# A change to a kernel

A Trainium2 kernel in Tile for eight cores. Each change is traced through the code before it is run; then its result is given, and at the end why.

## The inputs

From the reference program:

~~~python
D_MODEL = 1024
BATCH = 1
SEQ = 2048
DEPTH = 1
D_MIX = D_MODEL
GROUP_W = D_MIX // 4
HEAD_DIM = 64
SC_WIDTH = GROUP_W
SC_KERNEL = 3
CF_WIDTH = GROUP_W
CF_KERNEL = 31
POOL_WIDTH = GROUP_W
POOL_WINDOWS = (2, 4, 8, 16)
POOL_GROUPS = len(POOL_WINDOWS)
POOL_GW = POOL_WIDTH // POOL_GROUPS
NSA_HEADS = GROUP_W // HEAD_DIM
NSA_KV_DIM = HEAD_DIM
CMP_BLOCK = 32
CMP_STRIDE = 16
CMP_HIDDEN = 256
SLC_BLOCK = 64
SLC_TOPN = 16
WIN = 512
Q_BLOCK = 128
ROPE_THETA = 10000.0
N_EXPERTS = 16
N_GROUPS = 4
EXPERTS_PER_GROUP = N_EXPERTS // N_GROUPS
TOPK_GROUP = 1
TOP_K = 2
D_EXPERT = 512
MOE_BLOCK = 256
DN_ALPHA = (2 * DEPTH) ** 0.25
DN_BETA = (8 * DEPTH) ** -0.25
LN_EPS = 1e-5
NEG = -1e30
FORCE = 1e4
IN_WIDTH = sum(IN_SIZES)
kernel_name = "hymba_style_conv_pool_nsa_moe_deepnorm"
~~~

The reference program's inputs, by name, type and shape, before any split over the cores:

~~~text
x: bfloat16 [1, 2048, 1024]
w_in: bfloat16 [1, 1024, 2188]
conv_a_w: bfloat16 [1, 3, 256]
conv_b_w: bfloat16 [1, 31, 256]
conv_b_b: bfloat16 [1, 256]
cf_ln_g: bfloat16 [1, 256]
cf_ln_b: bfloat16 [1, 256]
pool_w: bfloat16 [1, 4, 64, 64]
pool_scale: bfloat16 [1, 256]
cmp_pe_k: bfloat16 [1, 32, 64]
cmp_pe_v: bfloat16 [1, 32, 64]
cmp_k_w1: bfloat16 [1, 2048, 256]
cmp_k_w2: bfloat16 [1, 256, 64]
cmp_v_w1: bfloat16 [1, 2048, 256]
cmp_v_w2: bfloat16 [1, 256, 64]
w_out: bfloat16 [1, 1024, 1024]
ln1_g: bfloat16 [1, 1024]
ln1_b: bfloat16 [1, 1024]
ln2_g: bfloat16 [1, 1024]
ln2_b: bfloat16 [1, 1024]
router_w: bfloat16 [1024, 16]
router_bias: bfloat16 [16]
moe_w_gate: bfloat16 [1, 16, 1024, 512]
moe_w_up: bfloat16 [1, 16, 1024, 512]
moe_w_down: bfloat16 [1, 16, 512, 1024]
~~~

## The kernel

This version passes the check below. Parts that the changes do not touch are left out, as marked.

~~~python
import numpy as np
import ml_dtypes
import concourse.bass as bass
import concourse.tile as tile
from concourse import mybir
BF = mybir.dt.bfloat16
F32 = mybir.dt.float32
I32 = mybir.dt.int32
F16 = mybir.dt.float16
ALU = mybir.AluOpType
ACTF = mybir.ActivationFunctionType
AX = mybir.AxisListType
GROUPS = [list(range(8))]
NEG = -1.0e30
ALPHA = 2.0 ** 0.25
EPS = 1e-5
USC = 1.0 / 64
NI = 6
BIG = float(2 ** 20)
CAP = 128.0 * NI
DBG = None
def input_shard_spec():
    return {}
def _tables():
# ... lines 25 to 37 left out
    iota = np.tile(ar(128)[None, :], (128, 1))
# ... lines 39 to 53 left out
    for c in range(8):
# ... lines 55 to 67 left out
        A = np.ones((128, 2, 32)); Bt = np.zeros((128, 2, 32)); bef = np.zeros((128, 2, 32))
# ... lines 69 to 98 left out
    per = np.concatenate([per, np.tile(iv[:, None, :], (1, 128, 1)).astype(np.float32)], 2)
# ... lines 100 to 112 left out
def kernel(tc, ins, outs):
    nc = tc.nc
    out = outs[0]
    V, S, G, T, Y = nc.vector, nc.scalar, nc.gpsimd, nc.tensor, nc.sync
# ... lines 117 to 123 left out
    x1all = nc.dram_tensor("x1all", [2048, 1024], BF)
    ysend = nc.dram_tensor("ysend", [2176, 1024], BF)
    yrecv = [nc.dram_tensor("yrecv%d" % j, [1024, 1024], BF) for j in range(2)]
    P = tc.sbuf_pool(name="pers", bufs=1)
    PS = tc.psum_pool(name="ps", bufs=1)
    with P as pp, PS as ps:
        def mm_t(name="mm"):
            return ps.tile([128, 512], F32, name=name, tag="mm", bufs=2)
        def at_t(name="at"):
            return ps.tile([128, 512], F32, name=name, tag="at", bufs=2)
        def tp_t(name="tp"):
            return ps.tile([128, 1024], BF, name=name, tag="tp", bufs=2)
        def pt(shape, dt, name):
            return pp.tile(shape, dt, name=name)
# ... lines 138 to 145 left out
        def pct(shape, dt, name):
            return pcp.tile(shape, dt, name=name)
        def p1t(shape, dt, name):
            return p1.tile(shape, dt, name=name)
        def p2t(shape, dt, name):
            return p2.tile(shape, dt, name=name)
        def wt(shape, dt, name, bufs=2):
            return wp.tile(shape, dt, name=name, bufs=bufs)
        def behind(op, other, why="order on the engine"):
            tc.add_manual_dep(op.ins, other.ins.name, mybir.DependencyInfo(mybir.DependencyClass.NoSync, mybir.DependencyReason.SCHED_ONLY), reason=why)
# ... lines 156 to 166 left out
        NPER = per.shape[2]
# ... lines 168 to 185 left out
        def cut(n):
            nonlocal o
            r = pr[:, o:o + n]
            o += n
            return r
# ... lines 191 to 205 left out
        def load_win(a, b):
            w_ = pct([128, 8, b - a], BF, "win%d" % a)
            last_win[0] = Y.dma_start(out=w_[:], in_=wsrc[:, :, a:b])
            chunks[(a, b)] = w_
        def win(k, a, b):
            for (lo, hi), w_ in chunks.items():
                if lo <= a and b <= hi:
                    return w_[:, k, a - lo:b - lo]
# ... lines 214 to 228 left out
        KA = p1t([128, 16, 128], BF, "KA")
        KW = p1t([128, 2, 5, 128], BF, "KW")
        KD = p1t([128, 2, 128], BF, "KD")
# ... lines 232 to 240 left out
        def late_loads():
            load_win(0, 768)
            ld = [Y.dma_start(out=wout[:], in_=ins["w_out"][0].rearrange("(k p) f -> p k f", p=128))]
            for i, nm in enumerate(("ln1_g", "ln1_b")):
                ld.append(Y.dma_start(out=lnv[:, i, :], in_=ins[nm][0].partition_broadcast(128)))
            ld.append(Y.dma_start(out=rw[:], in_=ins["router_w"][:, :].rearrange("(k p) e -> p k e", p=128)))
            ld.append(Y.dma_start(out=rb[:], in_=ins["router_bias"][:].partition_broadcast(128)))
            return ld + [last_win[0]]
# ... lines 249 to 260 left out
        V.tensor_scalar(out=xT[:, :, 0, 0:32], in0=th4[:, :, 0, :], scalar1=hmask, scalar2=None, op0=ALU.mult)
        V.tensor_copy(out=xT[:, :, 1, 0:32], in_=th4[:, :, 1, :])
# ... lines 263 to 266 left out
        V.tensor_copy(out=smT[:], in_=t[:, 0:136].rearrange("p (c k) -> p c k", c=2)[:, :, 0:67])
        peT = smT[:, 0, 35:67]
        pace = [None]
        def proj(ps_ap, lhs, halo):
            for k in range(8):
                mm = T.matmul(ps_ap, lhsT=lhs(k), rhs=(xT[:, k, :, :] if halo else xT[:, k, :, 32:160]), start=(k == 0), stop=(k == 7))
                if pace[0] is not None:
                    behind(mm, pace[0], "in step with the maxima")
        wks = pct([128, 8, 2, 64], BF, "wks")
        V.tensor_copy(out=wks[:], in_=chunks[(1792, 2188)][:, :, 128:384].rearrange("p k (a b) -> p k a b", b=128)[:, :, :, 0:64])
        mkv = p1t([128, 544], BF, "mkv")
        V.memset(mkv[:, 0:264], 0.0)
        mk = mkv[:, 0:264].rearrange("p (j t) -> p j t", t=132)[:, :, 0:128]
        pk = mm_t()
        proj(pk[:, 0:320], lambda k: win(k, 1792, 1920), True)
        kcT = pct([128, 2, 160], BF, "kcT")
        V.tensor_copy(out=kcT[:], in_=pk[:, 0:320].rearrange("p (j t) -> p j t", j=2))
# ... lines 284 to 291 left out
        V.tensor_tensor(out=t1[:], in0=ksw[:], in1=cosT, op=ALU.mult)
        V.tensor_tensor(out=t2[:], in0=pr2[:, 0:256], in1=sinT, op=ALU.mult)
        V.tensor_tensor(out=mk, in0=t1[:].rearrange("p (j t) -> p j t", j=2), in1=t2[:].rearrange("p (j t) -> p j t", j=2), op=ALU.add)
        gts = p1t([128, 2, 12], F32, "gts")
        mv = mkv[:, 264:528].rearrange("p (j f) -> p j f", j=2)
        for j in range(2):
            pv = mm_t()
# ... lines 299 to 303 left out
            S.activation(out=gts[:, j, :], in_=pv[:, 128:140], func=ACTF.Tanh, scale=0.5)
        V.memset(mkv[:, 264:528].rearrange("p (a b) -> p a b", b=66)[:, :, 64:66], 1.0)
        V.tensor_scalar(out=gts[:], in0=gts[:], scalar1=0.5, scalar2=0.5, op0=ALU.mult, op1=ALU.add)
        V.tensor_copy(out=KD[0:64], in_=mk[0:64])
        V.tensor_copy(out=KW[64:128, :, 4, :], in_=mk[64:128])
        blkT = pct([128, 32, 16], BF, "blkT")
        for j in range(2):
            for a in range(2):
                V.tensor_tensor(out=blkT[:, a * 16:(a + 1) * 16, j * 8:(j + 1) * 8],
                                in0=kcT[:, j, 16 + 16 * a:144 + 16 * a].rearrange("p (i b) -> p b i", b=16),
                                in1=peT[:, a * 16:(a + 1) * 16].unsqueeze(2).to_broadcast([128, 16, 8]), op=ALU.add)
        hidT = pct([128, 2, 2, 16], BF, "hidT")
        for kv in range(2):
# ... lines 317 to 325 left out
        for kv in range(2):
            for m in range(2):
                T.matmul(pc[kv * 64:kv * 64 + 64, 0:16], lhsT=cw2[:, kv, m, :], rhs=hidT[:, kv, m, :], start=(m == 0), stop=(m == 1))
        mkvw = V.tensor_scalar(out=mkv[:, 528:544], in0=pc[:, 0:16], scalar1=0.5, scalar2=None, op0=ALU.mult)
        dg = pct([128, 2, 34, 128], BF, "dg")
        def taps(ks, eng, after=None):
            for k in ks:
                for c in range(2):
                    sc2 = 1.0 if k < 3 else 0.5 / USC
                    tp = eng.tensor_scalar(out=dg[:, c, k, :], in0=ident, scalar1=smT[:, c, k:k + 1], scalar2=sc2, op0=ALU.mult, op1=ALU.mult)
                    if after is not None:
                        tc.add_manual_dep(tp.ins, after.ins.name, mybir.DependencyInfo(mybir.DependencyClass.Sync, mybir.DependencyReason.DATA), reason="behind the kv columns")
        akv = p1t([128, 8, 544], BF, "akv")
        with tc.collective(replica_groups=GROUPS, shared_outs=[akv[:]], sems=1) as cc:
            (recv,) = cc.sems
            inc = cc.remote_dma_broadcast_einops(akv[:], mkv[:], remote_sem=recv, repeat="R p f -> S p R f")
            for ld in late_loads():
                tc.add_manual_dep(ld.ins, cc.last_trigger.ins.name, mybir.DependencyInfo(mybir.DependencyClass.Sync, mybir.DependencyReason.DATA), reason="after the kv send")
# ... lines 344 to 348 left out
        QN = p1t([64, 2, 4, 128], BF, "QN")
        QS = p1t([128, 2, 4, 128], BF, "QS")
        QW = p1t([128, 2, 4, 128], BF, "QW")
# ... lines 352 to 354 left out
        for hp in range(2):
# ... lines 356 to 365 left out
            for hh in range(2):
# ... lines 367 to 370 left out
                S.copy(out=QN[:, :, h, :], in_=r3(qn[src, :]))
        yT = p1t([128, 10, 2, 128], BF, "yT")
        def w1t(shape, dt, name, bufs=2):
            return w1.tile(shape, dt, name=name, bufs=bufs)
        kcn = p1t([128, 128], BF, "kcn")
        V.tensor_copy(out=kcn[:, 0:64].rearrange("p (r i) -> p r i", i=8), in_=akv[:, :, 528:536])
# ... lines 377 to 381 left out
        V.tensor_copy(out=vcn[:], in_=t[:, 64:128])
        VW = p1t([128, 2, 4, 66], BF, "VW")
        avf = akv[:].rearrange("p r f -> p (r f)")
        def reg(eng, i, hi):
            return eng.value_load(ivt[0:1, i:i + 1], min_val=0, max_val=hi)
        KMAX = 7 * 544 + 132
# ... lines 388 to 397 left out
        VS = p1t([128, 15, 66], BF, "VS")
        for st in range(15):
            G.tensor_copy(out=VS[:, st, :], in_=avf[:, bass.ds(gs[st] + 264, 66)])
        jr = [reg(T, 15 + st, 1) for st in range(7)]
        ydT = yT
        att = {}
        u2 = pct([128, 2, 2, 160], F16, "u2")
# ... lines 405 to 413 left out
        def conv(j):
# ... lines 415 to 418 left out
            for c in range(2):
                for k in range(31):
                    tp = T.matmul(pb[:, c * 128:(c + 1) * 128], lhsT=u2[:, c, j, k + 2:k + 130], rhs=dg[:, c, 3 + k, :], start=False, stop=(c == 1 and k == 30), skip_group_check=True)
                    tc.add_manual_dep(tp.ins, pace[0].ins.name, mybir.DependencyInfo(mybir.DependencyClass.NoSync, mybir.DependencyReason.SCHED_ONLY), reason="in step with the maxima")
# ... lines 423 to 443 left out
            for a in range(4):
                T.transpose(t[:, a * 128:(a + 1) * 128], yb[:, a // 2, (a % 2) * 128:(a % 2) * 128 + 128], ident)
            V.tensor_copy(out=yT[:, 2:4, j, :], in_=t[:, 0:256].rearrange("p (c t) -> p c t", c=2))
            S.copy(out=yT[:, 8:10, j, :], in_=t[:, 256:512].rearrange("p (c t) -> p c t", c=2))
        dds = []
        def pooling():
# ... lines 450 to 473 left out
        def pool_mix():
            for c in range(2):
                dd = dds[c]
                py = mm_t()
                T.matmul(py[:, 0:256], lhsT=pw[:, c, :], rhs=dd[:].rearrange("p j t -> p (j t)"), start=True, stop=True)
                S.activation(out=yT[:, 4 + c].rearrange("p j t -> p (j t)"), in_=py[:, 0:256], func=ACTF.Copy, scale=smT[:, c, 34:35])
                yield
        def short_conv():
            for c in range(2):
# ... lines 483 to 498 left out
                for k in range(3):
                    T.matmul(pcv[:, 0:256], lhsT=dg[:, c, k, :], rhs=ua[:, :, 30 + k:158 + k], start=(k == 0), stop=(k == 2))
                V.tensor_tensor(out=yT[:, c].rearrange("p j t -> p (j t)"), in0=ab[:], in1=pcv[:, 0:256], op=ALU.mult)
                yield
        def fillers():
            yield from pooling()
            yield from conv(0)
            yield from pool_mix()
            yield from short_conv()
            yield from conv(1)
        filler = fillers()
        def fill(at):
            pace[0] = at
            next(filler, None)
        acc2 = ps.tile([128, 2, 512], F32, name="acc2", tag="acc2", bufs=1)
        def att_cmp(j):
            psc = acc2[:, j]
            T.matmul(psc, lhsT=ident, rhs=cmk[:, j, :].unsqueeze(1).to_broadcast([128, 4, 128]), start=True, stop=False, skip_group_check=True)
            for h in range(4):
                T.matmul(psc[:, h * 128:(h + 1) * 128], lhsT=QN[:, j, h, :], rhs=kcn[0:64, :], start=False, stop=(h == 3), skip_group_check=True)
# ... lines 519 to 561 left out
            V.tensor_tensor(out=fc[:], in0=rc[:], in1=g3[:, :, 0], op=ALU.mult)
            V.tensor_tensor(out=yd[:], in0=poc[:, 0:256].rearrange("p (h d) -> p h d", h=4), in1=fc[:].unsqueeze(2).to_broadcast([128, 4, 64]), op=ALU.mult)
            att[j] = (yd, g3, selb)
        MS = p1t([128, 4, 15, 2], F32, "MS")
        def qsel(st, rows):
            return QS[rows, 1] if st >= 7 else QS[rows, bass.ds(jr[st], 1)].rearrange("p o h t -> p (o h) t")
        def pass1(steps):
            for st in steps:
                pq = at_t()
                for h in range(4):
                    mmk = T.matmul(pq[:, h * 128:(h + 1) * 128], lhsT=qsel(st, slice(0, 128))[:, h, :], rhs=KA[:, st, :], start=True, stop=True)
                V.tensor_reduce(out=MS[:, :, st, :], in_=pq[:].rearrange("p (h b t) -> p h b t", h=4, t=64), axis=AX.X, op=ALU.max)
                fill(mmk)
        sel1 = p1t([128, 46], F32, "sel1")
        V.memset(sel1[:, 0:16], NEG)
        def att_max(j):
# ... lines 578 to 590 left out
            for w_ in range(2):
                pq = at_t()
                T.matmul(pq[:], lhsT=ident, rhs=tri.unsqueeze(1).to_broadcast([128, 4, 128]), start=True, stop=False, skip_group_check=True)
                for h in range(4):
                    if w_ == 0:
# ... lines 596 to 600 left out
            tmp = w1t([128, 4, 30], F32, "mtmp", 2)
            V.tensor_tensor(out=tmp[:, :, 0:2 * ns], in0=MS[:, :, 0:ns, :].rearrange("p h s b -> p h (s b)"), in1=selb[:, 0:2 * ns].unsqueeze(1).to_broadcast([128, 4, 2 * ns]), op=ALU.add)
            mx = w1t([128, 2, 4], F32, "mx", 2)
            V.tensor_reduce(out=mx[:, 0, :], in_=tmp[:, :, 0:2 * ns], axis=AX.X, op=ALU.max)
            tmpw = w1t([128, 4, 4], F32, "mtmpw", 2)
            V.tensor_tensor(out=tmpw[:], in0=Mw[:], in1=twv[:, j, :].unsqueeze(1).to_broadcast([128, 4, 4]), op=ALU.add)
            V.tensor_reduce(out=mx[:, 1, :], in_=tmpw[:], axis=AX.X, op=ALU.max)
            V.tensor_tensor(out=mx[:], in0=mx[:], in1=Md[:], op=ALU.max)
            V.tensor_scalar(out=mx[:], in0=mx[:], scalar1=-1.0, scalar2=None, op0=ALU.mult)
            AUG = w1t([128, 4, 128], BF, "AUG", 2)
            G.memset(AUG[:], 0.0)
            V.tensor_tensor(out=AUG[:, :, 0:4], in0=twv[:, j, :].unsqueeze(1).to_broadcast([128, 4, 4]), in1=mx[:, 1, :].unsqueeze(2).to_broadcast([128, 4, 4]), op=ALU.add)
            V.tensor_copy(out=AUG[:, :, 4], in_=mx[:, 1, :])
            V.tensor_tensor(out=AUG[:, :, 64:64 + 2 * ns], in0=selb[:, 0:2 * ns].unsqueeze(1).to_broadcast([128, 4, 2 * ns]), in1=mx[:, 0, :].unsqueeze(2).to_broadcast([128, 4, 2 * ns]), op=ALU.add)
            V.tensor_copy(out=AUG[:, :, 96], in_=mx[:, 0, :])
            t = tp_t()
# ... lines 617 to 620 left out
        def scores(lhs, rhs, mask, v, acc, first, last):
            pq = at_t()
            T.matmul(pq[:], lhsT=lhs, rhs=rhs, start=True, stop=mask is None, skip_group_check=True)
            if mask is not None:
                T.matmul(pq[:], lhsT=ident, rhs=mask.unsqueeze(1).to_broadcast([128, 4, 128]), start=False, stop=True, skip_group_check=True)
            pe = w1t([128, 512], BF, "pe", 4)
            S.activation(out=pe[:], in_=pq[:], func=ACTF.Exp)
            for h in range(4):
                T.matmul(acc[:, h * 65:(h + 1) * 65], lhsT=pe[:, h * 128:(h + 1) * 128], rhs=v,
                         start=(first and h == 0), stop=last, skip_group_check=True)
        def settle(j, acc, w_):
# ... lines 632 to 636 left out
            yt = w1t([128, 4, 64], F32, "yt")
            V.tensor_tensor(out=yt[:], in0=a3[:, :, 0:64], in1=rs[:].unsqueeze(2).to_broadcast([128, 4, 64]), op=ALU.mult)
            if w_ == 1:
                G.tensor_tensor(out=yd[:], in0=yd[:], in1=yt[:], op=ALU.add)
# ... lines 641 to 644 left out
            for c in range(2):
                T.transpose(t[:, c * 128:(c + 1) * 128], ydb[:, c * 128:(c + 1) * 128], ident)
            V.tensor_copy(out=yT[:, 6:8, j, :], in_=t[:, 0:256].rearrange("p (c t) -> p c t", c=2))
        def window(j):
            acc = mm_t()
            Q = QW[:, j].rearrange("p h t -> p (h t)")
            for b in range(5):
                scores(KW[:, j, b, :], Q, wtriT if b == 0 else triT if b == 4 else None,
                       VW[:, j, b, 0:65] if b < 4 else mv[:, j, 66:131], acc, b == 0, b == 4)
            settle(j, acc, 1)
        def own_block(j):
            scores(KD[:, j, :], QS[:, j].rearrange("p h t -> p (h t)"), triT, mv[:, j, 0:65], acc2[:, j], True, False)
        def blocks(steps):
            for st in steps:
                ac = acc2[:, 1] if st >= 7 else acc2[:, bass.ds(jr[st], 1)].rearrange("p o f -> p (o f)")
                scores(KA[:, st, :], qsel(st, slice(0, 128)).rearrange("p h t -> p (h t)"), None, VS[:, st, 0:65], ac, False, st in (6, 14))
# ... lines 661 to 674 left out
        def p_e(shape, dt, name):
            return pep.tile(shape, dt, name=name)
# ... lines 677 to 679 left out
        def load_expert(dst, w_, eid):
            res = []
            for t_, nm in zip(dst, ("moe_w_gate", "moe_w_up", "moe_w_down")):
                res.append(Y.dma_start(out=t_[:, w_], in_=ins[nm][0, bass.ds(eid, 1), :, :].rearrange("o (k p) f -> p (o k) f", p=128)))
            return res
        tab = pt([128, 16, 2], F32, "tab")
        G.tensor_copy(out=tab[:, :, 0], in_=iota16)
        G.tensor_copy(out=tab[:, :, 1], in_=ms[:, 16:17].to_broadcast([128, 16]))
        zt = pt([128, 512], BF, "zt")
        G.memset(zt[:], 0.0)
# ... lines 690 to 695 left out
        for b in range(2):
            loads.append(Y.dma_start(out=ysend[:, b * 512:(b + 1) * 512].rearrange("(a p) f -> p a f", p=128), in_=zt[:].unsqueeze(1).to_broadcast([128, 17, 512])))
        for ld in loads:
            tc.add_manual_dep(ld.ins, wkv.ins.name, mybir.DependencyInfo(mybir.DependencyClass.Sync, mybir.DependencyReason.DATA), reason="after kv gather")
        x1 = pt([128, 2, 1024], BF, "x1")
        gate = pt([128, 2, 16], F32, "gate")
        def layer_norm(z, gi, dst):
            st = wt([128, 2, 6], F32, "st")
# ... lines 704 to 716 left out
        V.tensor_scalar(out=rbh[:], in0=rb[:], scalar1=0.5, scalar2=None, op0=ALU.add)
        def mix(pz, j, ks, start, stop):
            for c in range(2):
                for i, k in enumerate(ks):
                    T.matmul(pz[c][:], lhsT=yT[:, k, j, :], rhs=wout[:, k if k < 8 else k - 6, c * 512:(c + 1) * 512],
                             start=(start and i == 0), stop=(stop and i == len(ks) - 1), skip_group_check=True)
        def outmix_a(j):
            pz = [mm_t() for c in range(2)]
            for a in range(2):
                for c in range(2):
                    T.matmul(pz[c][:], lhsT=(alh, all_)[a], rhs=xo[:, j, c * 512:(c + 1) * 512], start=(a == 0), stop=False, skip_group_check=True)
            mix(pz, j, (2, 3, 8, 9, 4, 5, 0, 1), False, False)
            return pz
        def outmix(j, pz):
            z = w1t([128, 1024], F32, "z", 1)
            x1l = w1t([128, 1024], BF, "x1l", 1)
            st = w1t([128, 2, 6], F32, "st")
            mix(pz, j, (6, 7), False, True)
            H = [slice(c * 512, (c + 1) * 512) for c in range(2)]
            for c in range(2):
                V.bn_stats(out=st[:, c, :], in_=pz[c][:])
            ag = w1t([128, 2], F32, "ag")
            V.bn_aggr(out=ag[:], in_=st[:])
            r = w1t([128, 2], F32, "lnr")
            V.tensor_scalar(out=r[:, 0:1], in0=ag[:, 1:2], scalar1=EPS, scalar2=None, op0=ALU.add)
            G.tensor_tensor(out=r[:, 0:1], in0=r[:, 0:1], in1=mhalf, op=ALU.pow)
            for c in range(2):
                V.scalar_tensor_tensor(out=z[:, H[c]], in0=pz[c][:], scalar=ag[:, 0:1], in1=lnv[:, 0, H[c]], op0=ALU.subtract, op1=ALU.mult)
            pl = pz[0]
            x1T = w1t([128, 2, 8, 128], BF, "x1T", 1)
            for c in range(2):
                V.scalar_tensor_tensor(out=z[:, H[c]], in0=z[:, H[c]], scalar=r[:, 0:1], in1=lnv[:, 1, H[c]], op0=ALU.mult, op1=ALU.add)
                S.copy(out=x1[:, j, H[c]], in_=z[:, H[c]])
                V.tensor_tensor(out=x1l[:, H[c]], in0=z[:, H[c]], in1=x1[:, j, H[c]], op=ALU.subtract)
                t = tp_t()
                for a, src in enumerate((x1[:, j, H[c]], x1l[:, H[c]])):
                    for k in range(4):
                        T.transpose(t[:, a * 512 + k * 128:a * 512 + (k + 1) * 128], src[:, k * 128:(k + 1) * 128], ident)
                    (V.tensor_copy if a else S.copy)(out=x1T[:, a, c * 4:c * 4 + 4].rearrange("p k t -> p (k t)"), in_=t[:, a * 512:(a + 1) * 512])
                    for k in range(4):
                        T.matmul(pl[:, 0:16], lhsT=x1T[:, a, c * 4 + k, :], rhs=rw[:, c * 4 + k, :], start=(k == 0 and a == 0 and c == 0), stop=(k == 3 and a == 1 and c == 1))
            th = w1t([128, 16], F32, "rth")
            S.activation(out=th[:], in_=pl[:, 0:16], func=ACTF.Tanh, scale=0.5)
            bi_ = w1t([128, 24], F32, "bia")
            V.scalar_tensor_tensor(out=bi_[:, 0:16], in0=th[:], scalar=0.5, in1=rbh[:], op0=ALU.mult, op1=ALU.add)
            aff = w1t([128, 16], F32, "aff")
            V.tensor_scalar(out=aff[:], in0=th[:], scalar1=0.5, scalar2=0.5, op0=ALU.mult, op1=ALU.add)
            b4 = bi_[:, 0:16].rearrange("p (g e) -> p g e", e=4)
            hi_ = w1t([128, 4, 2], F32, "hi_")
            lo_ = w1t([128, 4, 2], F32, "lo_")
            V.tensor_tensor(out=hi_[:], in0=b4[:, :, 0:4:2], in1=b4[:, :, 1:4:2], op=ALU.max)
            V.tensor_tensor(out=lo_[:], in0=b4[:, :, 0:4:2], in1=b4[:, :, 1:4:2], op=ALU.add)
            gs = w1t([128, 16], F32, "gs")
            g8 = w1t([128, 8], F32, "g8")
            V.memset(gs[:, 4:16], -3.0e30)
            V.tensor_tensor(out=gs[:, 0:4], in0=hi_[:, :, 0], in1=hi_[:, :, 1], op=ALU.add)
            V.tensor_tensor(out=lo_[:, :, 0], in0=lo_[:, :, 0], in1=lo_[:, :, 1], op=ALU.max)
            V.memset(g8[:, 1:8], -3.0e30)
            V.tensor_tensor(out=gs[:, 0:4], in0=gs[:, 0:4], in1=lo_[:, :, 0], op=ALU.max)
            V.memset(bi_[:, 16:24], -3.0e30)
            V.tensor_reduce(out=g8[:, 0:1], in_=gs[:, 0:4], axis=AX.X, op=ALU.max)
            V.match_replace(out=gs[:], in_to_replace=g8[:], in_values=gs[:], imm_value=-2.0e38)
            V.tensor_scalar(out=gs[:, 0:4], in0=gs[:, 0:4], scalar1=-2.0e38, scalar2=-1.0e30, op0=ALU.not_equal, op1=ALU.mult)
            V.tensor_tensor(out=b4, in0=b4, in1=gs[:, 0:4].unsqueeze(2).to_broadcast([128, 4, 4]), op=ALU.add)
            e8 = w1t([128, 8], F32, "e8")
            V.max(out=e8[:], in_=bi_[:])
            V.memset(e8[:, 2:8], -3.0e30)
            bj = w1t([128, 24], F32, "bj")
            V.match_replace(out=bj[:], in_to_replace=e8[:], in_values=bi_[:], imm_value=-2.0e38)
            wsum = w1t([128, 1], F32, "wsum")
            V.scalar_tensor_tensor(out=aff[:], in0=bj[:, 0:16], scalar=-2.0e38, in1=aff[:], op0=ALU.is_equal, op1=ALU.mult, accum_out=wsum[:])
            V.reciprocal(out=wsum[:], in_=wsum[:])
            V.tensor_scalar(out=gate[:, j, :], in0=aff[:], scalar1=wsum[:], scalar2=None, op0=ALU.mult)
        agate = pt([128, 2, 8, 16], F32, "agate")
        def exchange(j):
            with tc.collective(replica_groups=GROUPS, shared_outs=[agate[:, j], x1all[j * 1024:(j + 1) * 1024, :]], sems=2) as cc:
                r0, r1 = cc.sems
                dst = x1all[j * 1024:(j + 1) * 1024, :]
                i1 = cc.remote_dma_broadcast_einops(dst.rearrange("(R p) f -> p R f", R=8), x1[:, j, :], remote_sem=r1, repeat="R p f -> S p R f")
                i0 = cc.remote_dma_broadcast_einops(agate[:, j], gate[:, j, :], remote_sem=r0, repeat="R p e -> S p R e")
                cc.wait_inc(r0, i0, acquire=[agate[:, j]])
                cc.wait_inc(r1, i1, acquire=[dst])
        window(0)
        window(1)
        own_block(0)
        own_block(1)
        blocks(range(7))
        settle(0, acc2[:, 0], 0)
        mixed = outmix_a(0)
        outmix(0, mixed)
        exchange(0)
        blocks(range(7, 15))
        settle(1, acc2[:, 1], 0)
        mixed = outmix_a(1)
        outmix(1, mixed)
        exchange(1)
        if DBG:
            DBG("yT", yT[:]); DBG("mkv", mkv[:]); DBG("x1", x1[:]); DBG("gate", gate[:])
        w1_cm.__exit__(None, None, None)
        p1_cm.__exit__(None, None, None)
        p2_cm = tc.sbuf_pool(name="ph2", bufs=1, side="right", reuse_waits="tile")
        p2 = p2_cm.__enter__()
        wp_cm = tc.sbuf_pool(name="work2", bufs=2, side="right", reuse_waits="tile")
        wp = wp_cm.__enter__()
        agp = agate[:].rearrange("p j r e -> p (j r) e").rearrange("p t e -> p e t")
        mem = p2t([128, 16, 16], BF, "mem")
        V.tensor_scalar(out=mem[:], in0=agp, scalar1=0.0, scalar2=None, op0=ALU.is_gt)
        memb = p2t([128, 16, 16], BF, "memb")
        V.tensor_scalar(out=memb[:], in0=agp, scalar1=0.0, scalar2=BIG, op0=ALU.is_gt, op1=ALU.mult)
        on16 = p2t([128, 256], F32, "on16")
        V.memset(on16[:], 1.0)
        pm_ = mm_t()
        memf = mem[:].rearrange("p e t -> p (e t)")
        T.matmul(pm_[:, 256:512], lhsT=ones, rhs=memf, start=True, stop=True)
        T.matmul(pm_[:, 0:256], lhsT=ustr, rhs=memf, start=True, stop=False)
        T.matmul(pm_[:, 0:256], lhsT=ident, rhs=memb[:].rearrange("p e t -> p (e t)"), start=False, stop=True)
        cum = p2t([128, 16, 16], F32, "cum")
        V.tensor_tensor_scan(out=cum[:].rearrange("p e t -> p (e t)"), data0=on16[:], data1=pm_[:, 256:512], initial=0.0, op0=ALU.mult, op1=ALU.add)
        se = p2t([128, 17], F32, "se")
        V.memset(se[:, 0:1], 0.0)
        V.tensor_copy(out=se[:, 1:17], in_=cum[:, :, 15])
        nti = p2t([128, 16], I32, "nti")
        V.scalar_tensor_tensor(out=nti[:], in0=se[:, 1:17], scalar=127.0, in1=se[:, 0:16], op0=ALU.add, op1=ALU.subtract)
        V.tensor_scalar(out=nti[:], in0=nti[:], scalar1=-128, scalar2=None, op0=ALU.bitwise_and)
        ntf = p2t([128, 8, 2], F32, "ntf")
        V.tensor_copy(out=ntf[:].rearrange("p c e -> p (c e)"), in_=nti[:])
        base = p2t([128, 8, 2], F32, "base")
        V.memset(base[:], 0.0)
        V.tensor_copy(out=base[:, :, 1], in_=ntf[:, :, 0])
        st8 = p2t([128, 5, 8], F32, "st8")
        keep, spc, sic, nte, fst = [st8[:, i, :] for i in range(5)]
        own = p2t([128, 8], F32, "own")
        exc = p2t([128, 8], F32, "exc")
        spare = p2t([128, 8], F32, "spare")
        xic = p2t([128, 8], F32, "xic")
        V.tensor_copy(out=nte, in_=ntf[:, :, 0])
        V.tensor_tensor(out=own[:], in0=ntf[:, :, 0], in1=ntf[:, :, 1], op=ALU.add)
        V.tensor_scalar(out=keep, in0=own[:], scalar1=CAP, scalar2=None, op0=ALU.min)
        V.tensor_scalar(out=fst, in0=keep, scalar1=256.0, scalar2=None, op0=ALU.max)
        V.tensor_tensor(out=exc[:], in0=own[:], in1=keep, op=ALU.subtract)
        V.tensor_scalar(out=spare[:], in0=fst, scalar1=-1.0, scalar2=CAP, op0=ALU.mult, op1=ALU.add)
        V.tensor_tensor_scan(out=xic[:], data0=on16[:, 0:8], data1=exc[:], initial=0.0, op0=ALU.mult, op1=ALU.add)
        V.tensor_tensor_scan(out=sic, data0=on16[:, 0:8], data1=spare[:], initial=0.0, op0=ALU.mult, op1=ALU.add)
        V.tensor_tensor(out=spc, in0=sic, in1=spare[:], op=ALU.subtract)
        xs = p2t([128, 8], F32, "xs")
        V.tensor_tensor(out=xs[:], in0=xic[:], in1=exc[:], op=ALU.subtract)
        me = p2t([128, 5, 1], F32, "me")
        V.tensor_copy(out=me[:], in_=st8[:, :, bass.ds(vpid, 1)])
        kp_, sp_, si_, ne_, fs_ = [me[:, i, :] for i in range(5)]
        Qa = p2t([128, 16, 16], F32, "Qa")
        R = p2t([128, 16, 16], F32, "R")
        fl = lambda ap: ap.rearrange("p e t -> p (e t)")
        bc = lambda ap: ap.unsqueeze(2).to_broadcast([128, 16, 16])
        V.tensor_tensor(out=fl(Qa[:]), in0=pm_[:, 0:256], in1=fl(cum[:]), op=ALU.add)
        bs = p2t([128, 16], F32, "bs")
        V.tensor_tensor(out=bs[:], in0=base[:].rearrange("p c e -> p (c e)"), in1=se[:, 0:16], op=ALU.subtract)
        km1 = p2t([128, 1], F32, "km1")
        V.scalar_tensor_tensor(out=km1[:], in0=fs_, scalar=1.0, in1=sp_, op0=ALU.add, op1=ALU.subtract)
        xs2 = xs[:].unsqueeze(2).to_broadcast([128, 8, 2])
        rk = p2t([128, 8, 2], F32, "rk")
        V.tensor_scalar(out=rk[:], in0=xs2, scalar1=km1[:], scalar2=-CAP - BIG, op0=ALU.add, op1=ALU.add)
        rkf = rk[:].rearrange("p c e -> p (c e)")
        V.tensor_tensor(out=rkf, in0=rkf, in1=bs[:], op=ALU.add)
        lob = p2t([128, 8, 2], F32, "lob")
        V.tensor_scalar(out=lob[:], in0=xs2, scalar1=sp_, scalar2=km1[:], op0=ALU.max, op1=ALU.add)
        code = p2t([128, 16, 16], F32, "code")
        V.tensor_tensor(out=R[:], in0=Qa[:], in1=bc(rkf), op=ALU.add)
        V.tensor_tensor(out=code[:], in0=R[:], in1=bc(lob[:].rearrange("p c e -> p (c e)")), op=ALU.is_ge)
        V.tensor_tensor(out=code[:], in0=code[:], in1=R[:], op=ALU.mult)
        qw = p2t([128, 2, 16], F32, "qw")
        bw = p2t([128, 2], F32, "bw")
        V.tensor_scalar(out=bw[:], in0=bs[:, bass.ds(vpid * 2, 2)], scalar1=1.0 - BIG, scalar2=None, op0=ALU.add)
        V.tensor_tensor(out=qw[:], in0=Qa[:, bass.ds(vpid * 2, 2), :], in1=bw[:].unsqueeze(2).to_broadcast([128, 2, 16]), op=ALU.add)
        V.scalar_tensor_tensor(out=qw[:], in0=qw[:], scalar=CAP, in1=qw[:], op0=ALU.is_le, op1=ALU.mult)
        cw_ = code[:, bass.ds(vpid * 2, 2), :]
        V.scalar_tensor_tensor(out=cw_, in0=qw[:], scalar=0.0, in1=cw_, op0=ALU.max, op1=ALU.add)
        cd = p2t([128, 2, 16], F32, "cd")
        ct = code[:].rearrange("p e t -> p t e")
        V.tensor_reduce(out=cd[:, 0, :], in_=ct, axis=AX.X, op=ALU.max)
        V.tensor_reduce(out=cd[:, 1, :], in_=ct, axis=AX.X, op=ALU.add)
        V.tensor_tensor(out=cd[:, 1, :], in0=cd[:, 1, :], in1=cd[:, 0, :], op=ALU.subtract)
        ci = p2t([128, 2, 32], I32, "ci")
        V.tensor_scalar(out=ci[:, 0, :], in0=cd[:].rearrange("p k t -> p (k t)"), scalar1=-1.0, scalar2=None, op0=ALU.add)
        V.tensor_scalar(out=ci[:, 1, :], in0=ci[:, 0, :], scalar1=7, scalar2=None, op0=ALU.logical_shift_right)
        V.tensor_scalar(out=ci[:, 0, :], in0=ci[:, 0, :], scalar1=127, scalar2=None, op0=ALU.bitwise_and)
        cf = p2t([128, 2, 32], F32, "cf")
        V.tensor_copy(out=cf[:], in_=ci[:])
        eq = p2t([128, 32, NI], BF, "eq")
        V.tensor_tensor(out=eq[:], in0=cf[:, 1, :].unsqueeze(2).to_broadcast([128, 32, NI]), in1=iota16[:, 0:NI].unsqueeze(1).to_broadcast([128, 32, NI]), op=ALU.is_equal)
        eq4 = eq[:].rearrange("p (k t) n -> p k t n", k=2)
        cfb = p2t([128, 32], BF, "cfb")
        V.tensor_copy(out=cfb[:], in_=cf[:, 0, :])
        Rm = p2t([128, 2, 16, 2, NI], BF, "Rm")
        for k in range(2):
            V.tensor_tensor(out=Rm[:, k], in0=eq4[:, k].unsqueeze(2).to_broadcast([128, 16, 2, NI]), in1=tab[:].unsqueeze(3).to_broadcast([128, 16, 2, NI]), op=ALU.mult)
        oh = [(wt([128, 1024], BF, "yy", 2) if tb < 2 else p2t([128, 1024], BF, "oh%d" % tb))[:].rearrange("p (a b) -> p a b", b=128) for tb in range(4)]
        def onehot(tb, lo, hi):
            return V.tensor_tensor(out=oh[tb][:, lo:hi, :], in0=iota.unsqueeze(1).to_broadcast([128, hi - lo, 128]), in1=cfb[:, tb * 8 + lo:tb * 8 + hi].unsqueeze(2).to_broadcast([128, hi - lo, 128]), op=ALU.is_equal)
        onehot(0, 0, 8)
        for t8 in range(6):
            G.tensor_scalar(out=oh[2][:, t8, :], in0=iota, scalar1=cf[:, 0, 16 + t8:17 + t8], scalar2=None, op0=ALU.is_equal)
        for t8 in range(1, 8):
            S.activation(out=oh[3][:, t8, :], in_=iota, func=ACTF.Abs, bias=cf[:, 0, 24 + t8:25 + t8], scale=-1.0)
        S.activation(out=oh[3][:, 1:8, :], in_=oh[3][:, 1:8, :], func=ACTF.Relu, bias=on16[:, 0:1], scale=-1.0)
        onehot(1, 0, 8)
        onehot(2, 6, 8)
        ohl = onehot(3, 0, 1)
        def place(dst, rhs):
            for te in range(32):
                T.matmul(dst, lhsT=oh[te // 8][:, te % 8, :], rhs=rhs(te), start=(te == 0), stop=(te == 31))
        pL = at_t()
        place(pL[:, 0:2 * NI], lambda te: Rm[:, te // 16, te % 16].rearrange("p v n -> p (v n)"))
        L = p2t([128, 3, NI + 1], F32, "L")
        V.tensor_copy(out=L[:, 0:2, 0:NI], in_=pL[:, 0:2 * NI].rearrange("p (v n) -> p v n", v=2))
        idi = p2t([128, 3, NI + 1], I32, "idi")
        idg = p2t([128, NI], I32, "idg")
        V.scalar_tensor_tensor(out=idg[:], in0=L[:, 0, 0:NI], scalar=128.0, in1=L[:, 1, 0:NI], op0=ALU.mult, op1=ALU.add)
        last = [None]
        def gather(ig, name="xg", bufs=6):
            xg = wt([128, 1024], BF, name, bufs)
            last[0] = G.indirect_dma_start(out=xg[:], out_offset=None, in_=x1all[:, :], in_offset=bass.IndirectOffsetOnAxis(ap=ig, axis=0))
            return xg
        xgs = [gather(idg[:, i:i + 1]) for i in range(NI)]
        ee = p2t([128, 8, 2], F32, "ee")
        eef = ee[:].rearrange("p c e -> p (c e)")
        V.tensor_tensor(out=ee[:], in0=base[:], in1=ntf[:], op=ALU.add)
        V.tensor_scalar(out=eef, in0=eef, scalar1=-CAP, scalar2=0.0, op0=ALU.add, op1=ALU.max)
        V.tensor_tensor(out=ee[:], in0=ee[:], in1=xs[:].unsqueeze(2).to_broadcast([128, 8, 2]), op=ALU.add)
        ctf = p2t([128, 16], F32, "ctf")
        lo_ = p2t([128, 16], F32, "le_")
        tmp16 = p2t([128, 16], F32, "tmp16")
        rr = p2t([128, 2], F32, "rr")
        for a in range(2):
            thr = sp_ if a == 0 else rr[:, 0:1]
            V.tensor_scalar(out=lo_[:], in0=eef, scalar1=thr, scalar2=None, op0=ALU.is_le)
            V.tensor_reduce(out=ctf[:, 6 + a:7 + a], in_=lo_[:], axis=AX.X, op=ALU.add)
            V.scalar_tensor_tensor(out=tmp16[:], in0=lo_[:], scalar=1.0e9, in1=eef, op0=ALU.mult, op1=ALU.add)
            V.tensor_reduce(out=rr[:, a:a + 1], in_=tmp16[:], axis=AX.X, op=ALU.min)
        V.tensor_scalar(out=ctf[:, 6:8], in0=ctf[:, 6:8], scalar1=15.0, scalar2=None, op0=ALU.min)
        rI = p2t([128, 6], F32, "rI")
        V.tensor_scalar(out=rI[:], in0=i128, scalar1=sp_, scalar2=fs_, op0=ALU.add, op1=ALU.subtract)
        isf = p2t([128, 6], F32, "isf")
        sb_ = p2t([128, 6], F32, "sb_")
        V.tensor_scalar(out=isf[:], in0=i128, scalar1=fs_, scalar2=None, op0=ALU.is_ge)
        V.tensor_scalar(out=ctf[:, 0:6], in0=i128, scalar1=ne_, scalar2=None, op0=ALU.is_ge)
        V.tensor_scalar(out=sb_[:], in0=rI[:], scalar1=rr[:, 0:1], scalar2=2.0, op0=ALU.is_ge, op1=ALU.add)
        V.tensor_tensor(out=sb_[:], in0=sb_[:], in1=ctf[:, 0:6], op=ALU.subtract)
        V.tensor_tensor(out=sb_[:], in0=sb_[:], in1=isf[:], op=ALU.mult)
        V.tensor_tensor(out=ctf[:, 0:6], in0=ctf[:, 0:6], in1=sb_[:], op=ALU.add)
        ctl = p2t([1, 8], I32, "ctl")
        V.tensor_copy(out=ctl[:], in_=ctf[0:1, 0:8])
        ex0 = Y.value_load(ctl[0:1, 6:7], min_val=0, max_val=15)
        for ld in load_expert((wg, wu, wd), 2, ex0):
            tc.add_manual_dep(ld.ins, last[0].ins.name, mybir.DependencyInfo(mybir.DependencyClass.Sync, mybir.DependencyReason.DATA), reason="after the gathers")
        gt = p2t([128, 2, 16], F32, "gt")
        gv = p2t([128, 16, 16], F32, "gv")
        eqg = p2t([128, 16, 16], F32, "eqg")
        behind(V.scalar_tensor_tensor(out=gv[:], in0=code[:], scalar=0.0, in1=agp, op0=ALU.is_gt, op1=ALU.mult), ohl, "gates behind the lists")
        behind(V.tensor_tensor(out=eqg[:], in0=code[:], in1=cd[:, 0, :].unsqueeze(1).to_broadcast([128, 16, 16]), op=ALU.is_equal), ohl, "gates behind the lists")
        V.tensor_tensor(out=eqg[:], in0=eqg[:], in1=gv[:], op=ALU.mult)
        V.tensor_reduce(out=gt[:, 1, :], in_=gv[:].rearrange("p e t -> p t e"), axis=AX.X, op=ALU.add)
        V.tensor_reduce(out=gt[:, 0, :], in_=eqg[:].rearrange("p e t -> p t e"), axis=AX.X, op=ALU.add)
        V.tensor_tensor(out=gt[:, 1, :], in0=gt[:, 1, :], in1=gt[:, 0, :], op=ALU.subtract)
        Rg = p2t([128, 32, NI], BF, "Rg")
        V.tensor_tensor(out=Rg[:], in0=eq[:], in1=gt[:].rearrange("p k t -> p (k t)").unsqueeze(2).to_broadcast([128, 32, NI]), op=ALU.mult)
        pG = at_t()
        place(pG[:, 0:NI], lambda te: Rg[:, te, :])
        V.tensor_copy(out=L[:, 2, 0:NI], in_=pG[:, 0:NI])
        bad = p2t([128, NI], F32, "bad")
        V.scalar_tensor_tensor(out=bad[:], in0=rI[:], scalar=rr[:, 1:2], in1=isf[:], op0=ALU.is_ge, op1=ALU.mult)
        gs_ = p2t([128, NI], F32, "gs_")
        V.tensor_scalar(out=gs_[:], in0=bad[:], scalar1=-1.0, scalar2=1.0, op0=ALU.mult, op1=ALU.add)
        V.tensor_tensor(out=gs_[:], in0=gs_[:], in1=L[:, 2, 0:NI], op=ALU.mult)
        idf = p2t([128, 3, NI], F32, "idf")
        inv_ = p2t([128, 2, NI], F32, "inv_")
        V.scalar_tensor_tensor(out=idf[:, 0, :], in0=L[:, 0, 0:NI], scalar=128.0, in1=L[:, 1, 0:NI], op0=ALU.mult, op1=ALU.add)
        V.tensor_scalar(out=inv_[:, 0, :], in0=gs_[:], scalar1=0.0, scalar2=ms[:, 17:18], op0=ALU.is_le, op1=ALU.mult)
        V.tensor_scalar(out=inv_[:, 1, :], in0=L[:, 2, 0:NI], scalar1=0.0, scalar2=ms[:, 17:18], op0=ALU.is_le, op1=ALU.mult)
        V.tensor_tensor(out=idf[:, 1:3, :], in0=inv_[:], in1=idf[:, 0:1, :].to_broadcast([128, 2, NI]), op=ALU.add)
        V.tensor_copy(out=idi[:, :, 0:NI], in_=idf[:])
        def item(xg, isc, gcol, ev, nw):
            t = tp_t()
            for k in range(8):
                T.transpose(t[:, k * 128:(k + 1) * 128], xg[:, k * 128:(k + 1) * 128], ident)
            xgT = wt([128, 8, 128], BF, "xgT")
            V.tensor_copy(out=xgT[:].rearrange("p k t -> p (k t)"), in_=t[:])
            yield
            wgv, wuv, wdv = [w[:, 0:nw][:, bass.ds(ev, 1)] for w in (wg, wu, wd)]
            pg = mm_t()
            for k in range(8):
                T.matmul(pg[:], lhsT=xgT[:, k, :], rhs=wgv[:, 0, k, :], start=(k == 0), stop=(k == 7))
            sg = wt([128, 512], F32, "sg")
            S.activation(out=sg[:], in_=pg[:], func=ACTF.Silu)
            yield
            pu = mm_t()
            for k in range(8):
                T.matmul(pu[:], lhsT=xgT[:, k, :], rhs=wuv[:, 0, k, :], start=(k == 0), stop=(k == 7))
            hh = wt([128, 512], BF, "hh", 1)
            V.tensor_tensor(out=hh[:], in0=pu[:], in1=sg[:], op=ALU.mult)
            yield
            t = tp_t()
            for k in range(4):
                T.transpose(t[:, k * 128:(k + 1) * 128], hh[:, k * 128:(k + 1) * 128], ident)
            hT = wt([128, 512], BF, "hT")
            S.copy(out=hT[:], in_=t[:, 0:512])
            yield
            yy = wt([128, 1024], BF, "yy", 2)
            for c in range(2):
                py = at_t()
                for k in range(4):
                    T.matmul(py[:], lhsT=hT[:, k * 128:(k + 1) * 128], rhs=wdv[:, 0, k, c * 512:(c + 1) * 512], start=(k == 0), stop=(k == 3))
                if c:
                    V.tensor_scalar(out=yy[:, c * 512:(c + 1) * 512], in0=py[:], scalar1=gcol, scalar2=None, op0=ALU.mult)
                else:
                    S.activation(out=yy[:, c * 512:(c + 1) * 512], in_=py[:], func=ACTF.Copy, scale=gcol)
            G.indirect_dma_start(out=ysend[:, :], out_offset=bass.IndirectOffsetOnAxis(ap=isc, axis=0), in_=yy[:], in_offset=None, compute_op=ALU.add)
        ex1 = Y.value_load(ctl[0:1, 7:8], min_val=0, max_val=15)
        for ld in load_expert((wg, wu, wd), 3, ex1):
            tc.add_manual_dep(ld.ins, last[0].ins.name, mybir.DependencyInfo(mybir.DependencyClass.Sync, mybir.DependencyReason.DATA), reason="after the gathers")
        its = []
        for i in range(NI):
            nw = 2 if i < 2 else 3 if i == 2 else 4
            ev = T.value_load(ctl[0:1, i:i + 1], min_val=0, max_val=nw - 1)
            its.append(item(xgs[i], idi[:, 1, i:i + 1], gs_[:, i:i + 1], ev, nw))
        none = iter(())
        for n in (0, 1, 0, 0):
            next(its[n])
        for i in range(NI):
            nxt = its[i + 1] if i + 1 < NI else none
            next(nxt, None)
            next(its[i])
            next(its[i + 2] if i + 2 < NI else none, None)
            next(nxt, None)
            next(its[i], None)
        QO = p2t([128, 16, 2], F32, "QO")
        RO = p2t([128, 16, 2], F32, "RO")
        MO = p2t([128, 16, 2], F32, "MO")
        for j in range(2):
            for d_, s_ in ((QO, Qa), (RO, R), (MO, mem)):
                V.tensor_copy(out=d_[:, :, j:j + 1], in_=s_[:, :, bass.ds(vpid + 8 * j, 1)])
        V.tensor_tensor(out=QO[:], in0=QO[:], in1=bs[:].unsqueeze(2).to_broadcast([128, 16, 2]), op=ALU.add)
        sik = p2t([128, 8], F32, "sik")
        V.tensor_scalar(out=sik[:], in0=sic, scalar1=km1[:], scalar2=None, op0=ALU.add)
        c8 = p2t([128, 16, 2, 8], F32, "c8")
        for j in range(2):
            V.tensor_tensor(out=c8[:, :, j, :], in0=sik[:].unsqueeze(1).to_broadcast([128, 16, 8]), in1=RO[:, :, j].unsqueeze(2).to_broadcast([128, 16, 8]), op=ALU.is_le)
        cO = p2t([128, 16, 2], F32, "cO")
        V.tensor_reduce(out=cO[:], in_=c8[:], axis=AX.X, op=ALU.add)
        e2b = e2c.unsqueeze(2).to_broadcast([128, 16, 2])
        V.tensor_tensor(out=cO[:], in0=cO[:], in1=e2b, op=ALU.subtract)
        V.scalar_tensor_tensor(out=cO[:], in0=QO[:], scalar=CAP + BIG, in1=cO[:], op0=ALU.is_ge, op1=ALU.mult)
        V.tensor_tensor(out=cO[:], in0=cO[:], in1=e2b, op=ALU.add)
        cX = p2t([128, 2, 16, 2], F32, "cX")
        V.tensor_scalar(out=cX[:, 0], in0=cO[:], scalar1=-1.0, scalar2=7.0, op0=ALU.mult, op1=ALU.add)
        V.tensor_tensor(out=cX[:, 0], in0=cX[:, 0], in1=MO[:], op=ALU.mult)
        V.tensor_tensor(out=cX[:, 1], in0=cO[:], in1=MO[:], op=ALU.mult)
        rif = p2t([128, 2, 2], F32, "rif")
        V.tensor_reduce(out=rif[:], in_=cX[:].rearrange("p a e j -> p a j e"), axis=AX.X, op=ALU.max)
        V.tensor_scalar(out=rif[:, 0, :], in0=rif[:, 0, :], scalar1=-1.0, scalar2=7.0, op0=ALU.mult, op1=ALU.add)
        notsame = p2t([128, 2], F32, "notsame")
        V.tensor_tensor(out=notsame[:], in0=rif[:, 0, :], in1=rif[:, 1, :], op=ALU.not_equal)
        V.tensor_scalar(out=rif[:], in0=rif[:], scalar1=128.0, scalar2=ms[:, 16:17], op0=ALU.mult, op1=ALU.add)
        ridx = p2t([128, 2, 2], I32, "ridx")
        V.tensor_copy(out=ridx[:], in_=rif[:])
        tot = p2t([128, 4], F32, "tot")
        V.tensor_tensor(out=tot[:, 0:1], in0=si_, in1=xic[:, 7:8], op=ALU.min)
        cmpb = p2t([128, NI], F32, "cmpb")
        V.scalar_tensor_tensor(out=cmpb[:], in0=rI[:], scalar=tot[:, 0:1], in1=bad[:], op0=ALU.is_lt, op1=ALU.mult)
        V.tensor_reduce(out=tot[:, 1:2], in_=cmpb[:], axis=AX.X, op=ALU.add)
        V.tensor_reduce(out=tot[:, 2:3], in_=bad[:], axis=AX.X, op=ALU.add)
        V.tensor_scalar(out=tot[:, 2:3], in0=tot[:, 2:3], scalar1=-1.0, scalar2=float(NI), op0=ALU.mult, op1=ALU.add)
        V.tensor_tensor(out=tot[:, 3:4], in0=tot[:, 2:3], in1=tot[:, 1:2], op=ALU.add)
        ec6 = p2t([128, NI, 16], F32, "ec6")
        V.tensor_tensor(out=ec6[:], in0=eef.unsqueeze(1).to_broadcast([128, NI, 16]), in1=rI[:].unsqueeze(2).to_broadcast([128, NI, 16]), op=ALU.is_le)
        eF = p2t([128, NI], F32, "eF")
        V.tensor_reduce(out=eF[:], in_=ec6[:], axis=AX.X, op=ALU.add)
        V.tensor_scalar(out=eF[:], in0=eF[:], scalar1=15.0, scalar2=None, op0=ALU.min)
        ctl2 = p2t([1, 10], I32, "ctl2")
        V.tensor_copy(out=ctl2[:, 0:6], in_=eF[0:1, :])
        V.tensor_copy(out=ctl2[:, 6:10], in_=tot[0:1, :])
# ... lines 1097 to 1113 left out
        of = out[0].rearrange("(b p) d -> p b d", p=128)
# ... lines 1115 to 1117 left out
        H = [slice(c * 512, (c + 1) * 512) for c in range(2)]
        pz2 = []
        for j in range(2):
            V.tensor_scalar(out=dgn[:, j, :], in0=ident, scalar1=notsame[:, j:j + 1], scalar2=None, op0=ALU.mult)
            pz2.append([(at_t if j else mm_t)() for c in range(2)])
            for c in range(2):
                for a in range(2):
                    T.matmul(pz2[j][c][:], lhsT=(alh, all_)[a], rhs=x1[:, j, H[c]], start=(a == 0), stop=False, skip_group_check=True)
        with tc.collective(replica_groups=GROUPS, shared_outs=[yrecv[0][:, :], yrecv[1][:, :], every[:]], sems=4) as cc:
            sm4 = cc.sems
            def a2a(j):
                return cc.remote_dma_broadcast_einops(yrecv[j][:, :].rearrange("(R p) f -> p R f", R=8),
                                                      ysend[j * 1024:(j + 1) * 1024, :].rearrange("(S p) f -> p S f", S=8),
                                                      remote_sem=sm4[j], rearrange="R p S f -> S p R f")
            def fetch(j):
                ys = []
                for a in range(2):
                    yy = wt([128, 1024], BF, "xg", 6)
                    G.indirect_dma_start(out=yy[:], out_offset=None, in_=yrecv[j][:, :], in_offset=bass.IndirectOffsetOnAxis(ap=ridx[:, a, j:j + 1], axis=0))
                    ys.append(yy)
                return ys
# ... lines 1139 to 1158 left out
            def send(j):
                return cc.remote_dma_broadcast_einops(every[:, j], om[:, j], remote_sem=sm4[2 + j], repeat="R p f -> S p R f")
# ... lines 1161 to 1182 left out
~~~

## The check

Each version is built for the chip and then run in the instruction-level simulator with its race detector on. The run must end, and the outputs must be finite and agree with the reference within bounds. A version can fail by a data race, a semaphore race, a deadlock, NaN or inf, wrong values, a read of memory that it has not written, or a refusal by the build. The simulator fills memory that was never written with NaN and refuses most reads of bytes that still belong to an earlier tile. Tile gives a tile its slot at its first write; tiles of one tag take their slots in the order in which the code first writes them, while other ready work may be reordered; a deadlock over slots is found when the kernel is built.

## Change 1, to the kernel above

~~~diff
--- before.py
+++ after.py
@@ -810,8 +810,6 @@
         mixed = outmix_a(1)
         outmix(1, mixed)
         exchange(1)
-        if DBG:
-            DBG("yT", yT[:]); DBG("mkv", mkv[:]); DBG("x1", x1[:]); DBG("gate", gate[:])
         w1_cm.__exit__(None, None, None)
         p1_cm.__exit__(None, None, None)
         p2_cm = tc.sbuf_pool(name="ph2", bufs=1, side="right", reuse_waits="tile")
@@ -983,7 +981,7 @@
         place(pG[:, 0:NI], lambda te: Rg[:, te, :])
         V.tensor_copy(out=L[:, 2, 0:NI], in_=pG[:, 0:NI])
         bad = p2t([128, NI], F32, "bad")
-        V.scalar_tensor_tensor(out=bad[:], in0=rI[:], scalar=rr[:, 1:2], in1=isf[:], op0=ALU.is_ge, op1=ALU.mult)
+        V.scalar_tensor_tensor(out=bad[:], in0=rI[:], scalar=sp_, in1=isf[:], op0=ALU.is_ge, op1=ALU.mult)
         gs_ = p2t([128, NI], F32, "gs_")
         V.tensor_scalar(out=gs_[:], in0=bad[:], scalar1=-1.0, scalar2=1.0, op0=ALU.mult, op1=ALU.add)
         V.tensor_tensor(out=gs_[:], in0=gs_[:], in1=L[:, 2, 0:NI], op=ALU.mult)
@@ -992,7 +990,9 @@
         V.scalar_tensor_tensor(out=idf[:, 0, :], in0=L[:, 0, 0:NI], scalar=128.0, in1=L[:, 1, 0:NI], op0=ALU.mult, op1=ALU.add)
         V.tensor_scalar(out=inv_[:, 0, :], in0=gs_[:], scalar1=0.0, scalar2=ms[:, 17:18], op0=ALU.is_le, op1=ALU.mult)
         V.tensor_scalar(out=inv_[:, 1, :], in0=L[:, 2, 0:NI], scalar1=0.0, scalar2=ms[:, 17:18], op0=ALU.is_le, op1=ALU.mult)
-        V.tensor_tensor(out=idf[:, 1:3, :], in0=inv_[:], in1=idf[:, 0:1, :].to_broadcast([128, 2, NI]), op=ALU.add)
+        V.scalar_tensor_tensor(out=idf[:, 1, :], in0=gs_[:], scalar=0.0, in1=idf[:, 0, :], op0=ALU.is_gt, op1=ALU.mult)
+        V.tensor_copy(out=idf[:, 2, :], in_=idf[:, 0, :])
+        V.tensor_tensor(out=idf[:, 1:3, :], in0=inv_[:], in1=idf[:, 1:3, :], op=ALU.add)
         V.tensor_copy(out=idi[:, :, 0:NI], in_=idf[:])
         def item(xg, isc, gcol, ev, nw):
             t = tp_t()
~~~

### Trace

1. Hunks, in order.
 a. The `if DBG:` pair after `exchange(1)` is removed. `DBG = None` at the top.
 b. The scalar operand of `bad` goes from `rr[:, 1:2]` to `sp_`. It touches `bad` [128,6] F32; readers are `gs_`, `cmpb`, `tot`.
 c. `idf` rows 1 and 2 are now filled from row 0, with row 1 masked by `gs_ > 0`; then `inv_` is added in place over `idf[:, 1:3, :]`. It feeds `idi` and so the scatter index `idi[:, 1, i:i + 1]`.
 No PSUM bank, semaphore, pool tag or tile is added.

2. Hunk a. With `DBG` None the branch emits no instruction, so no wait goes with it. Nothing changes in the program.

3. Hunk b, operand. `sp_` is `me[:, 1, :]`, [128,1] F32, written by `V.tensor_copy(out=me[:], in_=st8[:, :, bass.ds(vpid, 1)])`. Row 1 of `st8` is `spc`, written by `V.tensor_tensor(out=spc, in0=sic, in1=spare[:], ...)` before it. Rows keep, sic, nte and fst are written too. The Trainium skill's VectorE page allows a [P, 1] scalar read per partition, so the operand is legal.

4. What does `bad` become? `rI = i128 + sp_ - fs_`; `isf = i128 >= fs_`. The name i128 and its use suggest 0,128,...,640, though its definition is not printed. For any values, `rI >= sp_` means `i128 >= fs_`, and these are small whole numbers, exact in fp32. So `bad` equals `isf`. Example: fs_=256, sp_=384: rI = 128,256,384,512,640,768; isf = 0,0,1,1,1,1; bad = 0,0,1,1,1,1. With fs_=768 none is bad. Every spare item is thus marked bad, where formerly only those past a second foreign expert were.

5. Are the spilled tokens then lost? For a bad item `gs_ = (1 - bad) * L[:, 2]` is 0, so `item` adds zeros. The follow-on data is `cmpb = (rI < tot0) * bad`, with `tot0 = min(si_, xic[:, 7:8])`. If xic[7]=600 and si_=896, tot0=600: rI 384 and 512 count, so tot1=2, tot2=6-4=2, tot3=4, naming items 2 and 3, a contiguous range as bad is a suffix. `eF` counts `eef <= rI`, with 128-multiple segments, so item 2 (rI=384) gets the expert whose end first exceeds 384. These go into `ctl2`. The consumer, lines 1097 to 1113, is left out; the printed counts and experts are those a fallback over the bad items needs, and they do not depend on `rr`.

6. Does the gate survive for the fallback? `L[:, 2, 0:NI]` is not masked by `bad`, and `inv_[:, 1, :]` tests `L[:, 2]`. Row 2 of `idi` is therefore token plus `inv_[:, 1]`: the real token where the gate is positive, the dump index elsewhere. That agrees with the old row 2, as `V.tensor_copy(out=idf[:, 2, :], in_=idf[:, 0, :])` plus the add is the former broadcast add.

7. Row 1, for a bad item holding token 1500: the old form gave 1500 + `ms[:, 17:18]`. `ysend` has 2176 rows, 2048 plus 128, so a dump offset near 2048 would have gone beyond the end. The new row 1 is `(gs_ > 0) * token = 0`, plus `ms[:, 17:18]`. This is the index that an empty slot already had, since its placed token is 0. For a good item with positive gate: token*1 + 0. In range both ways; `ms` itself is filled in unseen lines.

8. Are the expert choices of the main items still legal? `ctf[:, 0:6]` becomes `ctf + (sb_ - ctf)*isf`, giving 2 or 3 for a spare item and 0 or 1 otherwise. It does not read `bad`. Items 0 and 1 have isf 0 because `fst` is at least 256, so `max_val=nw - 1` of 1 holds. Item 2 has `nw = 3`: at its earliest spare position rI = sp_, and `rr[:, 0:1]` is a minimum over ends above `sp_`, so sb_ gives 2. Closed.

9. Order and legality of the new lines. The three writers and readers of `idf` are all on VectorE. The skill says that engine's automatic per-op DRAIN does not make a same-engine read-after-write safe; Tile tracks these tile accesses and emits the semaphore wait. The in-place add has `out` and `in1` the same pattern, element on element, with F32 operands. Row 0 is written first by the unchanged line; all of rows 1 and 2 are written before the add. No unwritten byte is read.

10. DRAM side. More zero adds may land on dump rows of `ysend` than before; they are issued as separate `G.indirect_dma_start(... compute_op=ALU.add)` on a tracked tensor, so successive items are ordered by Tile. `rr[:, 1:2]` is merely unread now.

11. Weighing. No certain fault appears. The remaining risk is the unseen fallback, which now carries all spilled items. The riskiest new access is the scatter of a bad item, closed by `op0=ALU.is_gt, op1=ALU.mult` on `idf[:, 1, :]`. The forecast is a pass.

Verdict before the run: it passes the check (chance of passing: 77 in 100).

### Result

The version passed the check.

## Why change 1 passed

A near version read memory that it had not written, or went out of bounds:

~~~text
concourse.bass_interp.WorkerFailure: Worker process crashed during simulation: 1 (exit code 1), 2 (exit code 1)
Worker 1 raised ValueError: Out of bounds access - some indices were bigger than the bounds check: 2175. The first is 3062 as a uint32, in I-2803.
(The other workers' errors are in this exception's `raised`, and on stderr.)
~~~

From that version to this one:

~~~diff
--- before.py
+++ after.py
@@ -811,6 +811,4 @@
         outmix(1, mixed)
         exchange(1)
-        if DBG:
-            DBG("yT", yT[:]); DBG("mkv", mkv[:]); DBG("x1", x1[:]); DBG("gate", gate[:])
         w1_cm.__exit__(None, None, None)
         p1_cm.__exit__(None, None, None)
@@ -993,5 +991,7 @@
         V.tensor_scalar(out=inv_[:, 0, :], in0=gs_[:], scalar1=0.0, scalar2=ms[:, 17:18], op0=ALU.is_le, op1=ALU.mult)
         V.tensor_scalar(out=inv_[:, 1, :], in0=L[:, 2, 0:NI], scalar1=0.0, scalar2=ms[:, 17:18], op0=ALU.is_le, op1=ALU.mult)
-        V.tensor_tensor(out=idf[:, 1:3, :], in0=inv_[:], in1=idf[:, 0:1, :].to_broadcast([128, 2, NI]), op=ALU.add)
+        V.scalar_tensor_tensor(out=idf[:, 1, :], in0=gs_[:], scalar=0.0, in1=idf[:, 0, :], op0=ALU.is_gt, op1=ALU.mult)
+        V.tensor_copy(out=idf[:, 2, :], in_=idf[:, 0, :])
+        V.tensor_tensor(out=idf[:, 1:3, :], in0=inv_[:], in1=idf[:, 1:3, :], op=ALU.add)
         V.tensor_copy(out=idi[:, :, 0:NI], in_=idf[:])
         def item(xg, isc, gcol, ev, nw):
~~~

The place most likely to break is the scatter index of a spare item. With `scalar=sp_`, `bad` equals `isf`, since `rI = i128 + sp_ - fs_`. Every spare item is bad and its `gs_` is 0, so `inv_[:, 0, :]` adds `ms[:, 17:18]` to row 1.

The near version added that offset to the token itself, through `idf[:, 0:1, :].to_broadcast([128, 2, NI])`. A spare slot holding a real token then got token plus offset, while `ysend` has 2176 rows, last index 2175. The message gives that bound and the index 3062. The message names only I-2803. The bound fits `ysend`, and row 1 of `idf` is the only computed value in which the two versions differ, so the index is the one that `item` passes as `idi[:, 1, i:i + 1]`. The fill of `ms` is not printed.

This version multiplies the token by `gs_ > 0` first: `op0=ALU.is_gt, op1=ALU.mult` on `idf[:, 1, :]`. A bad slot's index is 0 plus the offset, which an empty slot already used; a good slot's is its token plus 0. Row 2 is copied unmasked, so its index is as before.

The bound is the message's; the arithmetic is the code's. The kernel before the change used the same sum, but its `bad` needed `rI >= rr[:, 1:2]`, beyond a second foreign expert, which the check's inputs likely never reached with a token.

On a chip. No chip run of this version is shown, and a pass in the simulator leaves that open.

The trace in hindsight. The forecast was right. Step 7 decided it: it found that token 1500 plus an offset near 2048 passes the end of the 2176 rows, and that the new mask leaves only the offset. The near run confirms the overflow with 3062 against 2175. Step 4's example recounts: `rI` 128 to 768 and `bad` 0,0,1,1,1,1; so does step 5's total of 2 + 2 = 4. Its `xic[7]=600` cannot arise, though: `ntf` holds multiples of 128 (`scalar1=-128` with `bitwise_and`) and `CAP` is 768, so `exc` and its sum are multiples of 128; 640 gives the same counts. Step 5 rested on left-out lines for the fallback, and step 7 on the unprinted fill of `ms`. The pass settles the open doubt about the fallback for the check's inputs only.

To carry over. When a change widens a mask that sends items to a dump row, check that the dump offset replaces the real index and is not added to it, and compare the largest sum with the destination's row count.
